# A change to a kernel

A Trainium2 kernel in raw Bass. Each change is traced through the code before it is run; then its result is given, and at the end why.

## The inputs

From the reference program:

~~~python
D_MODEL = 1024
BATCH = 1
SEQ = 256
DEPTH = 2
CHUNK = 64
Q_BLOCK = 128
EPS = 1e-6
ROPE_THETA = 10000.0
A_HEADS = D_MODEL // 128
A_DK = 64
A_DV = 64
B_HEADS = D_MODEL // 128
B_DH = 64
C_DH = 64
C_DV = 2 * C_DH
C_HEADS = D_MODEL // C_DV
N_GROUPS = 4
EXPERTS_PER_GROUP = 8
TOP_K_IN_GROUP = 2
D_EXPERT = D_MODEL // 2
N_EVEN = (DEPTH + 1) // 2
N_ODD = DEPTH // 2
_EVEN_COLS = (A_HEADS * A_DK, A_HEADS * A_DK, A_HEADS * A_DV, A_HEADS * A_DV,
              B_HEADS * B_DH, B_HEADS * B_DH, B_HEADS * B_DH, B_HEADS)
EVEN_IN = sum(_EVEN_COLS)
EVEN_SPLITS = tuple(int(c) for c in np.cumsum(_EVEN_COLS)[:-1])
EVEN_OUT = A_HEADS * A_DV + B_HEADS * B_DH
ODD_IN = C_HEADS * (2 * C_DH + 2 * C_DH + C_DV)
ODD_OUT = C_HEADS * C_DV
GRID_W = 64
CTX_LEN = 256
N_EVEN_2 = (DEPTH + 1) // 2
N_ODD_2 = DEPTH // 2
N_MOD = 6
D_FF = 4 * D_MODEL
HEAD_DIM = D_MODEL // 16
MLA_HEADS = 8
MLA_NOPE = HEAD_DIM
MLA_ROPE = HEAD_DIM // 2
MLA_V = HEAD_DIM
GQA_HEADS = 8
def setup_inputs(seed=0):
    out = dict(first_inputs(seed))
    for name, value in second_inputs(seed + 1).items():
        if name != "x":
            out[name + "_2"] = value
    return out
def setup_inputs(seed=0):
    import zlib
    import numpy as np
    out = dict(_drawn_inputs(seed))
    spreads = {}
    factors = {'hgrn_out_norm': 2.874,
     'fox_q_norm': 3.998,
     'fox_k_norm': 3.068,
     'diff_q_norm': 2.743,
     'diff_lambda_k2': 2.895,
     'norm1_g_2': 3.045,
     'norm2_g_2': 4.808,
     'a_q_a_g_2': 8.0,
     'a_kv_a_g_2': 8.0,
     'a_q_norm_g_2': 8.0,
     'a_k_norm_g_2': 8.0,
     'h_f_freq_2': 3.082,
     'final_g_2': 7.276,
     'h_conv_b_2': 5.323}
    for name, (base, spread) in spreads.items():
        noise = np.random.default_rng([zlib.crc32(name.encode()), seed]).standard_normal(out[name].shape)
        drawn = base * np.exp(spread * noise) if base else spread * noise
        out[name] = jnp.asarray(drawn.astype(out[name].dtype))
    for name, factor in factors.items():
        out[name] = (out[name] * factor).astype(out[name].dtype)
    return out
~~~

## The kernel

This version passes the check below. Parts that the changes do not touch are left out, as marked.

~~~python
from contextlib import ExitStack
import numpy as np
import concourse.bass as bass
from concourse import mybir
F32 = mybir.dt.float32
I32 = mybir.dt.int32
U32 = mybir.dt.uint32
ALU = mybir.AluOpType
ACT = mybir.ActivationFunctionType
AX_X = mybir.AxisListType.X
P = 128
D = 1024
S = 256
NT = S // P
KD = D // P
SLAB = 4096
# ... lines 17 to 22 stand in the diff
LAMBDA_INIT = 0.8 - 0.6 * float(np.exp(-0.3))
TWO_PI_HI = 6.28125
TWO_PI_LO = float(2 * np.pi - 6.28125)
# ... lines 26 to 33 left out
    out, at = {}, 0
# ... lines 35 to 40 left out
class Unit:
    def __init__(self, bank, before):
        self.bank, self.before = bank, before
    def later(self, n):
        return Unit(self.bank, self.before + n)
class Plan:
# ... lines 47 to 49 left out
        self.units = {}
        self.slabs = {}
        self.n_slabs = 0
        self.last_reader = {}
    def take(self, name, n=1, banks=None):
        for _ in range(n):
            b = self.next if banks is None else banks[len(self.units.get(name, [])) % len(banks)]
            if banks is None:
                self.next = (self.next + 1) % 8
            self.units.setdefault(name, []).append(Unit(b, self.filled[b]))
            self.filled[b] += 1
    def slab(self, name, last_unit):
        self.slabs.setdefault(name, []).append(self.n_slabs)
        self.last_reader[self.n_slabs] = last_unit
# ... lines 64 to 76 left out
    def experts(self, name):
        self.next = 0
        for _ in range(N_EXPERTS):
            self.take(name + ".gate", 2, (0, 1))
            self.take(name + ".up", 2, (2, 3))
            self.take(name + ".down", 4, (4, 5, 6, 7))
# ... lines 83 to 88 stand in the diff
            self.take(name + ".hidden", 2, (0, 1))
            self.take(name + ".out", 4, (4, 5, 6, 7))
            self.slab(name, self.units[name + ".hidden"][-1])
            self.slab(name, self.units[name + ".out"][-1])
def make_plan():
# ... lines 94 to 110 left out
    p.take("fox_kT", 4)
    p.heads("fox", 8, 1)
    p.take("turn.even_out", 4)
# ... lines 114 to 119 stand in the diff
    p.take("diff_qT", 8)
    p.take("diff_kT", 8)
    p.heads("diff", 8, 2)
    p.take("turn.odd_out", 4)
# ... lines 124 to 129 stand in the diff
    p.take("turn.ctx", 4)
    p.stream("mla_cq", 1, 2)
    p.stream("mla_ckv", 1, 4)
# ... lines 133 to 171 left out
    p.stream("mod1.gate2", 2, 1)
    p.mlp("mlp1")
    return p
# ... lines 175 to 190 stand in the diff
        inv = (f32(10000.0) ** (-np.arange(nf, dtype=f32) / f32(nf))).astype(f32)
        ang = (place[:, :, None] * inv[None, None]).astype(f32)
        parts = [g(ang).reshape(NT, P, 2 * nf).transpose(1, 0, 2).reshape(P, -1) for g in (np.cos, np.sin)]
        return np.concatenate(parts, 1)
# ... lines 195 to 204 left out
    bands = np.linspace(1e-4, 7, 8, dtype=f32)
    fw = w[:, None] * bands[None]
    feats = np.zeros((P, S), f32)
    feats[:17] = np.concatenate([t_norm[:, None], np.cos(fw), -np.sin(fw)], 1).T
# ... lines 209 to 215 stand in the diff
    U = plan.units
    K = plan.slabs
    ctx = ExitStack()
    with ctx:
        def sb(name, cols, dt=F32):
            return ctx.enter_context(nc.sbuf_tensor(name, [P, cols], dt))
        sems = {}
        def sem(name):
            if name not in sems:
                sems[name] = ctx.enter_context(nc.semaphore(name))
            return sems[name]
        ring = sb("ring", RING * SLAB)
# ... lines 228 to 247 stand in the diff
            at, width = ROWS[name]
            return rows[:, at:at + (n or width)]
        def col(name, i=0, n=1, p=P):
            return cols[0:p, COLS[name][0] + i:COLS[name][0] + i + n]
        def at(start, n):
            assert start + n <= N_ARENA, (start, n)
            return arena[:, start:start + n]
        def over(ap, shape, axis):
            return ap.unsqueeze(axis).to_broadcast(shape)
        bank_full = [sem(f"bank{b}_full") for b in range(8)]
        bank_drained = [sem(f"bank{b}_drained") for b in range(8)]
        slab_loaded = [sem(f"slab{r}_loaded") for r in range(RING)]
# ... lines 260 to 263 left out
        vec_step = sem("vec_step")
        act_step = sem("act_step")
        def full(eng, u):
# ... lines 267 to 283 stand in the diff
        hg_cum = at(EV + 3072, 1024)
        hg_i = at(EV + 4096, 1024).rearrange("p (t d) -> p t d", t=NT)
        hg_g = at(EV + 5120, 1024)
        fx_q = at(EV + 6144, 1024)
# ... lines 288 to 295 left out
        fx_qT = at(EV + 9216, 2048)
        fx_kT = at(EV + 11264, 2048)
        fx_T = at(EV + 5120, 1024)
        fx_L = at(EV + 6144, 1536)
# ... lines 300 to 315 stand in the diff
        c_wide = at(4096, 2048)
        shift, scale = at(6144, 1024), at(7168, 1024)
        shift_c, scale_c = at(8192, 1024), at(9216, 1024)
# ... lines 319 to 338 left out
        gate = at(6144, 1024)
        gate2 = at(8256, 1024)
        dft = at(0, 2048)
        cosT, sinT, icos, isin = [dft[:, 512 * i:512 * (i + 1)].rearrange("p (k f) -> p k f", k=NT) for i in range(4)]
        f_sum = at(2048, 2048)
# ... lines 344 to 351 stand in the diff
        y_im = xT[:, 0:2048]
        prod = [rows[:, 0:512], rows[:, 512:1024]]
        def dma_done(eng, name, n=1):
            eng.wait_ge(sem(name), 16 * n)
        s_sum, s_std, s_inv = stat[:, 0:32], stat[:, 32:64], stat[:, 64:96]
        eps_col, lam, neg_lam = stat[:, 96:97], stat[:, 97:98], stat[:, 98:99]
        lb_col, one_less_lb = stat[:, 100:104], stat[:, 104:108]
        neg_max = stat[:, 112:120].rearrange("p (a m g) -> p a m g", a=2, m=2)
        exp_sum = stat[:, 120:136].rearrange("p (a m g) -> p a m g", a=4, m=2)
        exp_inv = stat[:, 136:152].rearrange("p (a m g) -> p a m g", a=4, m=2)
# ... lines 362 to 367 stand in the diff
        CAUSAL = [(0, 0, P), (1, P, 2 * P)]
        W_IN = A["even_w_in"]
        def view_k(ap, k, n):
            return ap[:, 0:k * n].rearrange("p (k n) -> p k n", k=k)
# ... lines 372 to 395 left out
        def _(sp):
            def load(idx, src, turn=0, slab_idx=None):
                r = idx % RING
                if idx >= RING:
                    reader = plan.last_reader[idx - RING]
                    sp.wait_ge(bank_full[reader.bank], reader.before + 1)
                dst = slab_ap(idx)
                if len(src.shape) == 3:
                    dst = view_k(dst, src.shape[1], src.shape[2])
                    sp.dma_start(dst, src).then_inc(slab_loaded[r], 16)
                else:
                    sp.dma_start(dst[0:src.shape[0], 0:src.shape[1]], src).then_inc(slab_loaded[r], 16)
# ... lines 408 to 410 left out
            def expert_source(layer, e, which):
                w = (A["moe_w_gate"], A["moe_w_up"], A["moe_w_down"])[which]
                k = KD if which < 2 else 4
                return w[bass.ds(layer * N_EXPERTS + e, 1)].rearrange("a (k p) n -> p (a k) n", p=P)
            def experts(layer):
                name = f"moe{layer}"
# ... lines 417 to 430 stand in the diff
                    load(K[f"mlp{layer}"][2 * j], part(w1, 512 * j, 512))
                    load(K[f"mlp{layer}"][2 * j + 1],
                         w2[512 * j:512 * (j + 1), :].rearrange("(k p) n -> p k n", p=P))
# ... lines 434 to 450 left out
            sp.wait_ge(sem("result_ready"), 1)
            sp.dma_start(out.rearrange("(t p) d -> p t d", p=P), u3).then_inc(sem("stored"), 16)
            sp.wait_ge(sem("stored"), 16)
        @block.gpsimd
        def _(pool):
            def load(name, dst, src):
                pool.dma_start(dst, src).then_inc(sem(name), 16)
# ... lines 458 to 480 left out
            pool.wait_ge(sem("moe_done"), 2)
# ... lines 482 to 506 left out
            pool.wait_ge(bank_full[turned.bank], turned.before + 1)
# ... lines 508 to 518 left out
        def _(pe):
            mm = nc.tensor.matmul
            def claim(u):
                if u.before:
                    pe.wait_ge(bank_drained[u.bank], u.before)
            def tell(ins, u):
                ins.then_inc(bank_full[u.bank], 1)
# ... lines 526 to 634 left out
            for u in U["level128"]:
                drained(pe, u)
# ... lines 637 to 667 left out
            def moe(layer):
                name = f"moe{layer}"
                pe.wait_ge(normed, 2 * layer + 2)
# ... lines 671 to 675 left out
                for tile in range(NT):
                    for k in range(KD):
                        at_k = layer * 288 + k * 36
# ... lines 679 to 686 stand in the diff
                            idx = first + EXPERT_SLABS * e + w
                            pe.wait_ge(slab_loaded[idx % RING], i * 16 + 16 * (idx // RING + 1))
                            slab = view_k(slab_ap(idx), KD, 512)
                            for j, u in enumerate(units):
                                pe.wait_ge(bank_drained[u.bank], u.before)
# ... lines 692 to 698 left out
                        pe.wait_ge(slab_loaded[idx % RING], i * 16 + 16 * (idx // RING + 1))
                        for u in ups[1]:
                            pe.wait_ge(bank_drained[u.bank], u.before + 1)
                        slab = view_k(slab_ap(idx), 4, D)
                        for j in range(4):
                            u = U[name + ".down"][4 * e + j].later(i * 2)
                            pe.wait_ge(bank_drained[u.bank], u.before)
# ... lines 706 to 807 left out
            def mlp(layer):
                name = f"mlp{layer}"
                for j in range(8):
# ... lines 811 to 816 left out
                    slab = view_k(slab_ap(idx + 1), 4, D)
# ... lines 818 to 848 left out
            for n in range(2):
# ... lines 850 to 861 left out
                for j, u in enumerate(U[f"filter_dft{n}"]):
                    kind, ft, half = j // 4, j // 2 % 2, j % 2
                    claim(u)
                    pe.wait_ge(sem("filter_sums"), 2 * n + kind + 1)
                    table, src = ((cosT, f_sum), (sinT, f_diff))[kind]
# ... lines 867 to 884 left out
            for n in range(2):
                if n == 1:
                    pe.wait_ge(sem("hyena_y"), 4)
                for j, u in enumerate(U[f"dft{n}"]):
                    ft, half, kind = j // 4, j // 2 % 2, j % 2
# ... lines 890 to 920 left out
        def _(act):
            act_fn = nc.scalar.activation
            calls = [0]
            steps = [0]
            def link(ins):
                steps[0] += 1
                ins.then_inc(act_step, 1)
                act.wait_ge(act_step, steps[0])
# ... lines 929 to 933 left out
            def copy_out(u, dst, src, func=ACT.Copy):
                full(act, u)
                act_fn(dst, src, func).then_inc(bank_drained[u.bank], 1)
# ... lines 937 to 948 left out
            act_fn(lb_col, s_inv[:, 0:4], ACT.Sigmoid).then_inc(sem("lb_ready"), 1)
# ... lines 950 to 960 left out
            act_fn(hg_qh, hg_f, ACT.Ln).then_inc(sem("hgrn_logf"), 1)
            act.wait_ge(sem("fox_absf"), 1)
            link(act_fn(small[:, 464:480], small[:, 464:480], ACT.Exp))
            act_fn(small[:, 464:480], small[:, 464:480], ACT.Ln, bias=1.0).then_inc(sem("fox_softplus"), 1)
            for n in range(6):
                act.wait_ge(sem("hgrn_exponents"), n + 1)
                src, dst = at(0, 1024), at(1024, 1024)
                if n == len(HGRN_LEVELS):
                    act_fn(hg_kh, src, ACT.Exp, scale=-1.0).then_inc(sem("hgrn_exps"), 1)
                    act_fn(dst, src, ACT.Exp).then_inc(sem("hgrn_exps"), 1)
                else:
                    act_fn(dst, src, ACT.Exp).then_inc(sem("hgrn_exps"), 1)
# ... lines 973 to 998 left out
            def full_attend(name):
                for s in range(17):
                    if s < 16:
# ... lines 1002 to 1005 left out
                        act_fn(b2_P[:, (s % 2) * 512:(s % 2 + 1) * 512], banks[u.bank][:, :], ACT.Exp,
                               bias=neg_max[:, s % 2, 0, 0:1],
                               accum_out=exp_sum[:, s % 4, 0, 0:1]).then_inc(bank_drained[u.bank], 1)
# ... lines 1009 to 1013 left out
            masked_attend("fox", 1, fx_L, fx_T, "fox_exp")
            turn("turn.even_out", xT3)
            def moe(layer):
# ... lines 1017 to 1025 stand in the diff
                            up = U[name + ".up"][2 * e + j].later(i * 2)
                            act.wait_ge(bank_drained[up.bank], up.before)
                            act.wait_ge(bank_full[u.bank], u.before + 1)
                            act_fn(silu_g[:, j * 512:(j + 1) * 512], banks[u.bank][:, :], ACT.Silu)\
                                .then_inc(bank_drained[u.bank], 1)
# ... lines 1031 to 1037 left out
            act_fn(od_tab[:, 0:128], od_tab[:, 0:128], ACT.Sin).then_inc(sem("rope_ready"), 1)
            act.wait_ge(sem("lam_sums"), 1)
            act_fn(small[:, 480:482], small[:, 480:482], ACT.Exp).then_inc(sem("lam_exps"), 1)
# ... lines 1041 to 1049 left out
            act_fn(small[:, 464:480], small[:, 464:480], ACT.Silu).then_inc(sem("c_silu"), 1)
# ... lines 1051 to 1056 left out
            for j, u in enumerate(U["mla_ckv"]):
                full(act, u)
                link(act_fn(z_kr[:, j * 32:(j + 1) * 32], banks[u.bank][:, 256:288], ACT.Copy))
                act_fn(c_kv[:, j, :], banks[u.bank][:, 0:256], ACT.Copy).then_inc(bank_drained[u.bank], 1)
            for j, u in enumerate(U["gqa_q"]):
                copy_out(u, z_gq[:, j * 512:(j + 1) * 512], banks[u.bank][:, :])
            for j, u in enumerate(U["gqa_kv"]):
                full(act, u)
                link(act_fn(z_gk[:, j * P:(j + 1) * P], banks[u.bank][:, 0:P], ACT.Copy))
                act_fn(z_gv[:, j, :], banks[u.bank][:, P:2 * P], ACT.Copy).then_inc(bank_drained[u.bank], 1)
# ... lines 1067 to 1079 left out
            for j, u in enumerate(U["mla_kv"]):
                half, t = j // 4, j % 4
                src = banks[u.bank][:, :].rearrange("p (h d) -> p h d", h=4)
                full(act, u)
                link(act_fn(ml_k4[:, t, 4 * half:4 * half + 4, 0:64], src[:, :, 0:64], ACT.Copy))
                act_fn(ml_v[:, t, 4 * half:4 * half + 4, :], src[:, :, 64:P], ACT.Copy)\
                    .then_inc(bank_drained[u.bank], 1)
# ... lines 1087 to 1096 left out
            act_fn(small[:, 464:480], small[:, 464:480], ACT.Silu).then_inc(sem("c_silu"), 1)
            root(D, NT)
            turn("turn.n1_1", xT3)
            for i in range(3):
                act.wait_ge(sem("filter_angle"), i + 1)
                act_fn(f_h[0:64, :], at(10240, 256)[0:64, :], ACT.Sin).then_inc(sem("filter_h"), 1)
# ... lines 1103 to 1133 left out
        def _(dve):
# ... lines 1135 to 1139 left out
            def link(ins):
                steps[0] += 1
                ins.then_inc(vec_step, 1)
                dve.wait_ge(vec_step, steps[0])
            def drain(ins, u):
                ins.then_inc(bank_drained[u.bank], 1)
                dve.wait_ge(bank_drained[u.bank], u.before + 1)
            def tell(ins, name, count=None):
                told[name] = told.get(name, 0) + 1
                ins.then_inc(sem(name), 1)
                dve.wait_ge(sem(name), told[name])
# ... lines 1151 to 1172 left out
            def norm(src, dst, g):
# ... lines 1174 to 1177 left out
                for t in range(NT):
                    ins = v.scalar_tensor_tensor(d3[:, t], s3[:, t], s_inv[:, t:t + 1], g, ALU.mult, ALU.mult)
# ... lines 1180 to 1229 left out
            def rotate(x, groups, axes, nf, cos, sin, tmp):
                shape = [P, groups, axes, nf] if axes > 1 else [P, groups, nf]
# ... lines 1232 to 1253 left out
            def masked_attend(name, maps, mask, L, dv, o, done, combine=None):
                for s in range(10):
# ... lines 1256 to 1271 left out
                    if s >= 2:
# ... lines 1273 to 1278 left out
                        for t in range(NT):
                            dst = o[:, t, a * dv:(a + 1) * dv]
                            src = banks[u.bank][:, t * dv:(t + 1) * dv]
# ... lines 1282 to 1290 left out
            def full_attend(name, o):
                for s in range(18):
                    if s < 16:
                        u = U[name + ".logits"][s]
                        full(dve, u)
                        if s >= 2:
                            before = U[name + ".logits"][s - 2]
# ... lines 1298 to 1338 left out
            for j, u in enumerate(U["fox_k"]):
                full(dve, u)
                drain(v.tensor_copy(fx_k[:, j * 512:(j + 1) * 512], banks[u.bank][:, :]), u)
# ... lines 1342 to 1350 left out
            drain(v.tensor_copy(small[:, 480:496], banks[u.bank][:, 0:16]), u)
            link(v.memset(hg_qh, 0.0))
            link(v.memset(hg_kh, 0.0))
            for u in U["hgrn_q"]:
                drained(dve, u)
# ... lines 1356 to 1359 left out
            for n, L in enumerate(list(HGRN_LEVELS) + [None, P]):
# ... lines 1361 to 1364 left out
                if L:
                    blocks = lambda a: a.rearrange("p (b w l) -> p b w l", w=2, l=L)
                    first, second = (lambda a: blocks(a)[:, :, 0, :]), (lambda a: blocks(a)[:, :, 1, :])
# ... lines 1368 to 1383 left out
                for j, u in enumerate(U[name]):
                    full(dve, u)
                    src = banks[u.bank][:, :].rearrange("p (c t) -> p c t", c=4)
                    if L == P:
                        drain(v.tensor_copy(hg_P[:, 4 + j], src), u)
# ... lines 1389 to 1392 left out
                    if n == 0:
                        drain(v.tensor_tensor(dst, src, mask, ALU.mult), u)
                    else:
                        drain(v.scalar_tensor_tensor(t3, src, 3e38, mask, ALU.min, ALU.mult), u)
                        link(v.tensor_tensor(dst, dst, t3, ALU.add))
            for u in U["hgrn_g"]:
                drained(dve, u)
            for t, u in enumerate(U["hgrn_o"]):
                full(dve, u)
                drain(v.tensor_copy(expo[:, t * 512:(t + 1) * 512], banks[u.bank][:, :]), u)
# ... lines 1403 to 1416 left out
            def moe(layer):
                name = f"moe{layer}"
                norm_input()
                turn(f"turn.ffn{layer}", xT3)
                u = U[f"router{layer}"][0]
                full(dve, u)
# ... lines 1423 to 1468 stand in the diff
                            up_u = U[name + ".up"][2 * e + j].later(i * 2)
                            dve.wait_ge(bank_full[up_u.bank], up_u.before + 1)
                            dve.wait_ge(bank_drained[gate_u.bank], gate_u.before + 1)
                            last_down = U[name + ".down"][4 * e + 3].later(i * 2)
                            dve.wait_ge(bank_full[last_down.bank], last_down.before)
                            v.tensor_tensor(hidden[:, j * 512:(j + 1) * 512], silu_g[:, j * 512:(j + 1) * 512],
                                            banks[up_u.bank][:, :], ALU.mult).then_inc(bank_drained[up_u.bank], 1)
                        for j in range(4):
                            u = U[name + ".down"][4 * e + j].later(i * 2)
                            dve.wait_ge(bank_full[u.bank], u.before + 1)
                            dve.wait_ge(bank_drained[u.bank], u.before)
# ... lines 1480 to 1488 stand in the diff
            ang = od_tab[:, 0:128].rearrange("p (k t n) -> p k t n", k=2, t=NT)
            for kind in range(2):
                for t in range(NT):
                    link(v.tensor_scalar(ang[:, kind, t], row("inv_freq"), stat[:, 170 + t:171 + t], None, ALU.mult))
# ... lines 1493 to 1506 left out
            for i, (x, g) in enumerate(((od_q, "diff_q"), (od_k, "diff_k"))):
                for u in U["odd_in"][4 * i:4 * i + 4]:
                    drained(dve, u)
# ... lines 1510 to 1515 left out
            def combine(s):
# ... lines 1517 to 1521 left out
                for g, (c0, n) in enumerate(((0, P), (P, 2 * P))):
                    link(v.tensor_scalar(P0[:, c0:c0 + n], P0[:, c0:c0 + n], exp_inv[:, s % 4, 0, g:g + 1], None,
                                         ALU.mult))
                    ins = v.scalar_tensor_tensor(P0[:, c0:c0 + n], P1[:, c0:c0 + n], exp_inv[:, s % 4, 1, g:g + 1],
# ... lines 1526 to 1542 left out
            v.tensor_copy(stat[:, 160:161], g[:, 0:1]).then_inc(sem("gain_used"), 1)
            v.tensor_copy(stat[:, 161:162], u_buf[:, 0:1]).then_inc(normed, 1)
            turn("turn.n1_0", ctxT)
            turn("turn.ctx", xT3)
            for u in U["mla_cq"]:
                drained(dve, u)
            link(group_norm(z_cq, 2, 384, at(0, 768), row("mla_q_a")))
            for u in U["mla_ckv"]:
                drained(dve, u)
# ... lines 1552 to 1558 left out
            for u in U["gqa_q"]:
                drained(dve, u)
            link(v.tensor_scalar(row("gqa_q"), row("gqa_q"), 0.125, None, ALU.mult))
            link(group_norm(z_gq, 16, 64, at(0, 1024), row("gqa_q")))
            for u in U["gqa_kv"]:
                drained(dve, u)
# ... lines 1565 to 1771 left out
~~~

## The check

Each version is built for the chip and then run in the instruction-level simulator with its race detector on. The run must end, and the outputs must be finite and agree with the reference within bounds. A version can fail by a data race, a semaphore race, a deadlock, NaN or inf, wrong values, a read of memory that it has not written, or a refusal by the build. The simulator fills memory that was never written with NaN and refuses most reads of bytes that still belong to an earlier tile.

## Change 1, to the kernel above

~~~diff
--- before.py
+++ after.py
@@ -17,6 +17,8 @@
 RING = 6
 EPS = 1e-6
 N_EXPERTS = 32
+PAIRS = N_EXPERTS // 2
+SEATS = 64
 EXPERT_SLABS = 3
 HGRN_LEVELS = (64, 32, 16, 8)
 LAST_BLOCK = 8
@@ -83,6 +85,8 @@
             self.slab(name, self.units[name + ".gate"][-1])
             self.slab(name, self.units[name + ".up"][-1])
             self.slab(name, self.units[name + ".down"][-1])
+        for idx in self.slabs[name][-RING:]:
+            self.last_reader[idx] = self.units[name + ".down"][-1]
     def mlp(self, name):
         self.next = 0
         for _ in range(8):
@@ -114,6 +118,7 @@
     p.stream("even_out", 2, 2)
     p.take("turn.ffn0", 4)
     p.take("router0")
+    p.take("rank0")
     p.experts("moe0")
     p.take("turn.mix1", 4)
     p.stream("odd_in", 6, 2)
@@ -124,6 +129,7 @@
     p.stream("odd_out", 2, 2)
     p.take("turn.ffn1", 4)
     p.take("router1")
+    p.take("rank1")
     p.experts("moe1")
     p.stream("mod0.pre1", 4, 2)
     p.take("turn.n1_0", 4)
@@ -175,16 +181,15 @@
 def constants():
     f32 = np.float32
     s, t = np.meshgrid(np.arange(P), np.arange(P), indexing="ij")
-    resident = np.concatenate([np.eye(P), np.ones((P, 2 * P))], 1).astype(f32)
-    tri = (s <= t).astype(f32)
+    resident = np.concatenate([np.eye(P), np.ones((P, 2 * P)), np.broadcast_to(np.arange(SEATS), (P, SEATS)),
+                               s <= t], 1).astype(f32)
     low = np.where(t <= s, 0.0, -1e30)
     causal = np.concatenate([low, np.zeros((P, P)), low], 1)
     masks = [((t // (2 * L) == s // (2 * L)) & (t % (2 * L) >= L) & (s % (2 * L) < L)) for L in HGRN_LEVELS]
     masks.append((t // LAST_BLOCK == s // LAST_BLOCK) & (s <= t))
-    even = np.concatenate([tri, causal, *masks], 1).astype(f32)
+    even = np.concatenate([causal, *masks], 1).astype(f32)
     same = np.where(t // 64 <= s // 64, 0.0, -1e30)
     chunks = np.concatenate([same, np.zeros((P, P)), same], 1).astype(f32)
-    iota = np.broadcast_to(np.arange(8, dtype=f32), (P, 8))
     tok = np.arange(S)
     place = np.stack([tok // 64, tok % 64], 1).astype(f32)
     def rope(nf):
@@ -209,7 +214,7 @@
     deltas = np.abs(np.linspace(np.log(1e-2) / 1.5, np.log(1e-2) / 0.3, D, dtype=f32))
     window = np.exp(-t_norm[:, None] * deltas[None]).astype(f32)
     inv_freq = (f32(10000.0) ** (-np.arange(32, dtype=f32) / f32(32))).astype(f32)
-    return {"resident": np.concatenate([resident, iota], 1), "even_tables": even, "chunk_mask": chunks,
+    return {"resident": resident, "even_tables": even, "chunk_mask": chunks,
             "rope2d": rope2d, "dft": dft, "feats": feats, "window": window, "inv_freq": inv_freq}
 def build(nc, A, out):
     plan = make_plan()
@@ -228,20 +233,22 @@
         h = sb("h", NT * D)
         xT = sb("xT", KD * S)
         gain = sb("gain", 2 * D)
-        resident = sb("resident", 3 * P + 8)
+        resident = sb("resident", 4 * P + SEATS)
         rows = sb("rows", N_ROWS)
         cols = sb("cols", N_COLS)
         routers = sb("routers", 2 * KD * 36)
         w_fox_f = sb("w_fox_f", KD * 8)
-        stat = sb("stat", 192)
+        stat = sb("stat", 176)
         small = sb("small", 512)
-        N_ARENA = 19104
+        N_ARENA = 18920
         arena = sb("arena", N_ARENA)
         banks = [ctx.enter_context(nc.psum_tensor(f"bank{b}", [P, 512], F32)) for b in range(8)]
         ident = resident[:, 0:P]
         ones = resident[:, P:2 * P]
         ones256 = resident[:, P:3 * P]
+        seats = resident[:, 3 * P:3 * P + SEATS]
         iota8 = resident[:, 3 * P:3 * P + 8]
+        tri = resident[:, 3 * P + SEATS:4 * P + SEATS]
         h3 = h[:, :].rearrange("p (t d) -> p t d", t=NT)
         xT3 = xT[:, :].rearrange("p (k s) -> p k s", k=KD)
         def row(name, n=None):
@@ -267,17 +274,27 @@
             eng.wait_ge(bank_full[u.bank], u.before + 1)
         def drained(eng, u):
             eng.wait_ge(bank_drained[u.bank], u.before + 1)
+        def moe_unit(layer, bank, nth, i):
+            kind, j = ((".gate", 0), (".gate", 1), (".up", 0), (".up", 1), (".down", 0), (".down", 1), (".down", 2),
+                       (".down", 3))[bank]
+            first = U[f"moe{layer}{kind}"][j]
+            assert first.bank == bank
+            return Unit(bank, i * 2 + (first.before + nth))
+        def short_path(eng, layer):
+            eng.wait_ge(sem("counted"), layer + 1)
+            most = eng.alloc_register(f"most{layer}")
+            eng.reg_load(most, most_tokens[0:1, layer:layer + 1])
+            return eng.If_lt(most, SEATS + 1)
         def slab_ap(idx):
             r = idx % RING
             return ring[:, r * SLAB:(r + 1) * SLAB]
         u_buf = at(0, 2048)
         u3 = u_buf.rearrange("p (t d) -> p t d", t=NT)
         scratch = at(2048, 2048)
-        even_tables = at(4096, 128 + 384 + 640)
-        tri = even_tables[:, 0:128]
-        causal = even_tables[:, 128:512]
-        level_mask = [even_tables[:, 512 + 128 * i:640 + 128 * i] for i in range(5)]
-        EV = 4096 + 1152
+        even_tables = at(4096, 384 + 640)
+        causal = even_tables[:, 0:384]
+        level_mask = [even_tables[:, 384 + 128 * i:512 + 128 * i] for i in range(5)]
+        EV = 4096 + 1024
         hg_f = at(EV, 1024)
         hg_q = at(EV + 1024, 1024)
         hg_k = at(EV + 2048, 1024)
@@ -300,16 +317,26 @@
         att_P = at(0, 2048)
         silu_g = at(4096, 1024)
         hidden = at(5120, 1024)
-        comb = at(6144, 64).rearrange("p (t e) -> p t e", t=NT)
+        comb = at(6720, 2 * 34).rearrange("p (t e) -> p t e", t=NT)
+        rank = at(6788, 2 * 34).rearrange("p (t e) -> p t e", t=NT)
+        routed = at(6856, 64).rearrange("p (t e) -> p t e", t=NT)
+        sel = at(6920, 256).rearrange("p (t c) -> p t c", t=NT)
+        weighted = at(7176, 256).rearrange("p (t c) -> p t c", t=NT)
+        weightedT = at(7432, 256)
+        seated = at(7688, 1024).rearrange("p (k c) -> p k c", k=KD)
+        pair_silu = at(8712, 512).rearrange("p (e c) -> p e c", e=2)
+        pair_hidden = at(9224, 512).rearrange("p (e c) -> p e c", e=2)
+        pair_yT = at(9736, 1024).rearrange("p (k c) -> p k c", k=KD)
+        pair_y = at(10760, 1024)
         route = at(6208, 512)
         mlp_y = at(6208, 2048).rearrange("p (t d) -> p t d", t=NT)
         chunk_mask = at(4096, 384)
         od_q = at(4480, 2048)
         od_k = at(6528, 2048)
         od_v = at(8576, 2048).rearrange("p (t d) -> p t d", t=NT)
-        od_tab = at(10624, 256)
-        od_qT = at(10880, 4096)
-        od_kT = at(14976, 4096)
+        od_tab = small[:, 0:256]
+        od_qT = at(10624, 4096)
+        od_kT = at(14720, 4096)
         od_L = at(2048, 1536)
         od_T = at(4480, 1024)
         od_o = at(6528, 2048).rearrange("p (t d) -> p t d", t=NT)
@@ -344,8 +371,8 @@
         window = at(4096, 2048)
         h4 = at(6144, 4096)
         f_norm = rows[:, 0:1024]
-        spectra = at(10912, 8192)
-        hy_x = [at(2048, 2048), at(4096, 2048), at(8864, 2048)]
+        spectra = at(10728, 8192)
+        hy_x = [at(2048, 2048), at(4096, 2048), at(8680, 2048)]
         z_pad = at(6144, 2064)
         conv = rows[:, 0:1024]
         y_re = at(6144, 2048)
@@ -362,6 +389,7 @@
         route_logf = small[:, 448:464]
         pos_tile = ctx.enter_context(nc.sbuf_tensor("pos_tile", [P, NT], I32))
         od_o_flat = at(6528, 2048)
+        most_tokens = ctx.enter_context(nc.sbuf_tensor("most_tokens", [P, 2], I32))
         c_kv = z_ckv.rearrange("p (t d) -> p t d", t=4)
         f_h = small[:, 0:256]
         f_diff = h4[:, 0:2048]
@@ -417,14 +445,25 @@
                 first = K[name][0]
                 for j in range(RING):
                     load(first + j, expert_source(layer, j // EXPERT_SLABS, j % EXPERT_SLABS))
-                with sp.Fori(1, N_EXPERTS // 2) as i:
-                    for j in range(RING):
-                        reader = plan.last_reader[first + j]
-                        sp.wait_ge(bank_full[reader.bank], (i - 1) * 2 + reader.before + 1)
-                        dst = slab_ap(first + j)
-                        src = expert_source(layer, i * 2 + j // EXPERT_SLABS, j % EXPERT_SLABS)
-                        sp.dma_start(view_k(dst, src.shape[1], src.shape[2]), src)\
-                            .then_inc(slab_loaded[(first + j) % RING], 16)
+                def next_pair(i, j):
+                    dst = slab_ap(first + j)
+                    src = expert_source(layer, i * 2 + j // EXPERT_SLABS, j % EXPERT_SLABS)
+                    sp.dma_start(view_k(dst, src.shape[1], src.shape[2]), src)\
+                        .then_inc(slab_loaded[(first + j) % RING], 16)
+                with short_path(sp, layer):
+                    with sp.Fori(1, PAIRS) as i:
+                        for j in range(RING):
+                            e, which = j // EXPERT_SLABS, j % EXPERT_SLABS
+                            bank, nth = ((4 + 2 * e, 0), (5 + 2 * e, 0), (e, 1))[which]
+                            reader = moe_unit(layer, bank, nth, i - 1)
+                            sp.wait_ge(bank_full[bank], reader.before + 1)
+                            next_pair(i, j)
+                with sp.Else():
+                    with sp.Fori(1, PAIRS) as i:
+                        for j in range(RING):
+                            reader = plan.last_reader[first + j]
+                            sp.wait_ge(bank_full[reader.bank], (i - 1) * 2 + reader.before + 1)
+                            next_pair(i, j)
             def mlp(layer):
                 w1, w2 = A["mlp_w1"][layer], A["mlp_w2"][layer]
                 for j in range(8):
@@ -679,8 +718,82 @@
                         last = mm(banks[u.bank][:, tile * 36:(tile + 1) * 36], tokens(k, tile),
                                   routers[:, at_k:at_k + 36], start=(k == 0), stop=(k == KD - 1))
                 tell(last, u)
+                u = U[f"rank{layer}"][0]
+                claim(u)
+                pe.wait_ge(sem("routed"), layer + 1)
+                dst = banks[u.bank]
+                mm(dst[:, 0:32], tri, routed[:, 0], start=True, stop=True)
+                mm(dst[:, 32:64], ones, routed[:, 0], start=True, stop=False)
+                mm(dst[:, 32:64], tri, routed[:, 1], start=False, stop=True)
+                mm(dst[:, 64:96], ones, routed[:, 0], start=True, stop=False)
+                tell(mm(dst[:, 64:96], ones, routed[:, 1], start=False, stop=True), u)
+                with short_path(pe, layer):
+                    moe_short(layer)
+                with pe.Else():
+                    moe_dense(layer)
+            def moe_short(layer):
+                first = K[f"moe{layer}"][0]
+                def enter(u):
+                    pe.wait_ge(bank_drained[u.bank], u.before)
+                    return banks[u.bank]
+                def slab_of(i, j, k, n):
+                    idx = first + j
+                    pe.wait_ge(slab_loaded[idx % RING], i * 16 + 16 * (idx // RING + 1))
+                    return view_k(slab_ap(idx), k, n)
+                with pe.Fori(0, PAIRS) as i:
+                    pe.wait_ge(sem(f"seats{layer}"), i + 1)
+                    for t in range(NT):
+                        u = moe_unit(layer, t, 0, i)
+                        tell(nc.tensor.transpose(enter(u)[:, 0:P], weighted[:, t, :], ident), u)
+                    gathered = [moe_unit(layer, 2 + j, 0, i) for j in range(2)]
+                    for j, u in enumerate(gathered):
+                        dst = enter(u)
+                        for c in range(4):
+                            k = 4 * j + c
+                            for t in range(NT):
+                                last = mm(dst[:, c * P:(c + 1) * P], u3[:, t, k * P:(k + 1) * P], sel[:, t, :],
+                                          start=(t == 0), stop=(t == 1))
+                        tell(last, u)
+                    for u in gathered:
+                        drained(pe, u)
+                    for e in range(2):
+                        for w in range(2):
+                            slab = slab_of(i, EXPERT_SLABS * e + w, KD, 512)
+                            u = moe_unit(layer, 4 + 2 * e + w, 0, i)
+                            dst = enter(u)
+                            for f in range(4):
+                                for k in range(KD):
+                                    last = mm(dst[:, f * SEATS:(f + 1) * SEATS], slab[:, k, f * P:(f + 1) * P],
+                                              seated[:, k, e * SEATS:(e + 1) * SEATS], start=(k == 0), stop=(k == KD - 1))
+                            tell(last, u)
+                    for e in range(2):
+                        slab = slab_of(i, EXPERT_SLABS * e + 2, 4, D)
+                        drained(pe, moe_unit(layer, 5 + 2 * e, 0, i))
+                        u = moe_unit(layer, e, 1, i)
+                        dst = enter(u)
+                        for k in range(KD):
+                            for f in range(4):
+                                last = mm(dst[:, k * SEATS:(k + 1) * SEATS], slab[:, f, k * P:(k + 1) * P],
+                                          pair_hidden[:, e, f * SEATS:(f + 1) * SEATS], start=(f == 0), stop=(f == 3))
+                        tell(last, u)
+                    for e in range(2):
+                        drained(pe, moe_unit(layer, e, 1, i))
+                    for j in range(2):
+                        u = moe_unit(layer, 2 + j, 1, i)
+                        dst = enter(u)
+                        for c in range(4):
+                            last = nc.tensor.transpose(dst[:, c * P:(c + 1) * P], pair_yT[:, 4 * j + c, :], ident)
+                        tell(last, u)
+                    for j in range(2):
+                        drained(pe, moe_unit(layer, 2 + j, 1, i))
+                    for j in range(4):
+                        u = moe_unit(layer, 4 + j, 1, i)
+                        tell(mm(enter(u)[:, :], weightedT[:, (j // 2) * P:(j // 2 + 1) * P],
+                                pair_y[:, (j % 2) * 512:(j % 2 + 1) * 512], start=True, stop=True), u)
+            def moe_dense(layer):
+                name = f"moe{layer}"
                 first = K[name][0]
-                with pe.Fori(0, N_EXPERTS // 2) as i:
+                with pe.Fori(0, PAIRS) as i:
                     for e in range(2):
                         ups = [[x.later(i * 2) for x in U[name + kind][2 * e:2 * e + 2]] for kind in (".gate", ".up")]
                         for w, units in enumerate(ups):
@@ -1017,9 +1130,37 @@
                 name = f"moe{layer}"
                 root(D, NT)
                 turn(f"turn.ffn{layer}", xT3)
-                act.wait_ge(sem("route_exp_in"), layer + 1)
+                act.wait_ge(sem("routed"), layer + 1)
                 act_fn(route[:, 64:64 + 2 * 8], route[:, 64:64 + 2 * 8], ACT.Exp).then_inc(sem("route_exp_out"), 1)
-                with act.Fori(0, N_EXPERTS // 2) as i:
+                with short_path(act, layer):
+                    moe_short(layer)
+                with act.Else():
+                    moe_dense(layer)
+            def moe_short(layer):
+                def out_of(u, dst, src, func=ACT.Copy):
+                    act.wait_ge(bank_full[u.bank], u.before + 1)
+                    act_fn(dst, src, func).then_inc(bank_drained[u.bank], 1)
+                with act.Fori(0, PAIRS) as i:
+                    for t in range(NT):
+                        u = moe_unit(layer, t, 0, i)
+                        out_of(u, weightedT[:, t * P:(t + 1) * P], banks[u.bank][:, 0:P])
+                    for j in range(2):
+                        u = moe_unit(layer, 2 + j, 0, i)
+                        out_of(u, seated[:, 4 * j:4 * j + 4, :], banks[u.bank][:, :].rearrange("p (k c) -> p k c", k=4))
+                    for e in range(2):
+                        u = moe_unit(layer, 4 + 2 * e, 0, i)
+                        act.wait_ge(bank_drained[5 + 2 * e], moe_unit(layer, 5 + 2 * e, 0, i).before)
+                        out_of(u, pair_silu[:, e, :], banks[u.bank][:, 0:4 * SEATS], ACT.Silu)
+                    for e in range(2):
+                        u = moe_unit(layer, e, 1, i)
+                        out_of(u, pair_yT[:, :, e * SEATS:(e + 1) * SEATS],
+                               banks[u.bank][:, :].rearrange("p (k c) -> p k c", k=KD))
+                    for j in range(2):
+                        u = moe_unit(layer, 2 + j, 1, i)
+                        out_of(u, pair_y[:, j * 512:(j + 1) * 512], banks[u.bank][:, :])
+            def moe_dense(layer):
+                name = f"moe{layer}"
+                with act.Fori(0, PAIRS) as i:
                     for e in range(2):
                         for j in range(2):
                             u = U[name + ".gate"][2 * e + j].later(i * 2)
@@ -1423,46 +1564,90 @@
                 lg = route[:, 256:328]
                 drain(v.tensor_copy(lg, banks[u.bank][:, 0:72]), u)
                 best, place = route[:, 0:8], route[:, 16:24].bitcast(U32)
-                padded, sel, group_hot = route[:, 32:40], route[:, 40:48], route[:, 128:136]
+                padded, picked = route[:, 32:40], route[:, 40:48]
                 ex = route[:, 64:80].rearrange("p (t n) -> p t n", t=NT)
-                keep = route[:, 336:400]
+                keep = [route[:, 336 + 32 * t:368 + 32 * t] for t in range(NT)]
+                both = route[:, 400:408]
+                link(v.memset(padded, -1e30))
+                link(v.memset(route[:, 64:80], 0.0))
+                link(v.memset(comb[:, :, 32:34], 0.0))
+                link(v.memset(rank[:, :, 32:34], -1.0))
                 for t in range(NT):
                     g4 = lg[:, t * 36:t * 36 + 4]
-                    link(v.memset(padded, -1e30))
                     link(v.tensor_copy(padded[:, 0:4], g4))
                     link(v.max(best, padded))
                     link(v.max_index(place, best, padded))
                     link(v.tensor_copy(route[:, 24:32], place))
-                    hot = keep[:, t * 32:t * 32 + 4]
+                    hot = keep[t][:, 0:4]
                     link(v.tensor_scalar(hot, iota8[:, 0:4], route[:, 24:25], None, ALU.is_equal))
                     link(v.tensor_scalar(ex[:, t, 0:4], g4, best[:, 0:1], None, ALU.subtract))
                     e3 = lg[:, t * 36 + 4:t * 36 + 36].rearrange("p (g e) -> p g e", g=4)
-                    link(v.tensor_scalar(sel, e3[:, 0], hot[:, 0:1], None, ALU.mult))
+                    link(v.tensor_scalar(picked, e3[:, 0], hot[:, 0:1], None, ALU.mult))
                     for g in range(1, 4):
-                        link(v.scalar_tensor_tensor(sel, e3[:, g], hot[:, g:g + 1], sel, ALU.mult, ALU.add))
-                    link(v.max(best, sel))
-                    link(v.max_index(place, best, sel))
+                        link(v.scalar_tensor_tensor(picked, e3[:, g], hot[:, g:g + 1], picked, ALU.mult, ALU.add))
+                    link(v.max(best, picked))
+                    link(v.max_index(place, best, picked))
                     link(v.tensor_copy(route[:, 24:32], place))
                     link(v.tensor_tensor(ex[:, t, 4:5], best[:, 1:2], best[:, 0:1], ALU.subtract))
-                    link(v.memset(ex[:, t, 5:8], 0.0))
                     for r in range(2):
-                        link(v.tensor_scalar(keep[:, t * 32 + 8 + 8 * r:t * 32 + 16 + 8 * r], iota8,
-                                             route[:, 24 + r:25 + r], None, ALU.is_equal))
-                tell(v.tensor_copy(route[:, 12:13], route[:, 0:1]), "route_exp_in")
+                        link(v.tensor_scalar(keep[t][:, 8 + 8 * r:16 + 8 * r], iota8, route[:, 24 + r:25 + r], None,
+                                             ALU.is_equal))
+                    link(v.tensor_tensor(both, keep[t][:, 8:16], keep[t][:, 16:24], ALU.add))
+                    link(v.tensor_tensor(routed[:, t].rearrange("p (g e) -> p g e", g=4), over(hot, [P, 4, 8], 2),
+                                         over(both, [P, 4, 8], 1), ALU.mult))
+                tell(v.tensor_copy(route[:, 12:13], route[:, 0:1]), "routed")
                 dve.wait_ge(sem("route_exp_out"), layer + 1)
                 for t in range(NT):
-                    k = keep[:, t * 32:t * 32 + 32]
-                    hot = k[:, 0:4]
+                    hot = keep[t][:, 0:4]
                     link(v.tensor_reduce(route[:, 80:81], ex[:, t, 0:4], AX_X, ALU.add))
                     link(v.tensor_scalar(route[:, 81:82], ex[:, t, 4:5], 1.0, None, ALU.add))
                     link(v.reciprocal(route[:, 82:84], route[:, 80:82]))
                     link(v.tensor_tensor(route[:, 84:85], route[:, 82:83], route[:, 83:84], ALU.mult))
                     link(v.tensor_tensor(route[:, 85:86], route[:, 84:85], ex[:, t, 4:5], ALU.mult))
-                    link(v.tensor_scalar(sel, k[:, 8:16], route[:, 84:85], None, ALU.mult))
-                    link(v.scalar_tensor_tensor(sel, k[:, 16:24], route[:, 85:86], sel, ALU.mult, ALU.add))
-                    for g in range(4):
-                        link(v.tensor_scalar(comb[:, t, 8 * g:8 * g + 8], sel, hot[:, g:g + 1], None, ALU.mult))
-                with dve.Fori(0, N_EXPERTS // 2) as i:
+                    link(v.tensor_scalar(both, keep[t][:, 8:16], route[:, 84:85], None, ALU.mult))
+                    link(v.scalar_tensor_tensor(both, keep[t][:, 16:24], route[:, 85:86], both, ALU.mult, ALU.add))
+                    link(v.tensor_tensor(comb[:, t, 0:32].rearrange("p (g e) -> p g e", g=4), over(hot, [P, 4, 8], 2),
+                                         over(both, [P, 4, 8], 1), ALU.mult))
+                u = U[f"rank{layer}"][0]
+                full(dve, u)
+                ps = banks[u.bank]
+                link(v.tensor_tensor(rank[:, :, 0:32], ps[:, 0:64].rearrange("p (t e) -> p t e", t=NT), routed, ALU.mult))
+                link(v.tensor_scalar(rank[:, :, 0:32], rank[:, :, 0:32], -1.0, None, ALU.add))
+                drain(v.tensor_reduce(route[:, 14:15], ps[:, 64:96], AX_X, ALU.max), u)
+                tell(v.tensor_copy(most_tokens[:, layer:layer + 1], route[:, 14:15]), "counted")
+                with short_path(dve, layer):
+                    moe_short(layer)
+                with dve.Else():
+                    moe_dense(layer)
+                for j in range(4):
+                    drained(dve, U[name + ".down"][-4 + j])
+                tell(v.tensor_copy(stat[:, 164:165], stat[:, 163:164]), "moe_done")
+            def moe_short(layer):
+                def take_seats(i):
+                    for e in range(2):
+                        for t in range(NT):
+                            c = slice(e * SEATS, (e + 1) * SEATS)
+                            r, w = (x[:, t, bass.ds(i * 2 + e, 1)] for x in (rank, comb))
+                            v.tensor_scalar(sel[:, t, c], seats, r, None, ALU.is_equal)
+                            last = v.tensor_scalar(weighted[:, t, c], seats, r, w, ALU.is_equal, ALU.mult)
+                    last.then_inc(sem(f"seats{layer}"), 1)
+                take_seats(0)
+                with dve.Fori(0, PAIRS) as i:
+                    for e in range(2):
+                        up, gate_u = moe_unit(layer, 5 + 2 * e, 0, i), moe_unit(layer, 4 + 2 * e, 0, i)
+                        dve.wait_ge(bank_full[up.bank], up.before + 1)
+                        dve.wait_ge(bank_drained[gate_u.bank], gate_u.before + 1)
+                        v.tensor_tensor(pair_hidden[:, e, :], pair_silu[:, e, :], banks[up.bank][:, 0:4 * SEATS],
+                                        ALU.mult).then_inc(bank_drained[up.bank], 1)
+                    take_seats(i + 1)
+                    for j in range(4):
+                        u = moe_unit(layer, 4 + j, 1, i)
+                        dve.wait_ge(bank_full[u.bank], u.before + 1)
+                        dst = h3[:, j // 2, (j % 2) * 512:(j % 2 + 1) * 512]
+                        v.tensor_tensor(dst, dst, banks[u.bank][:, :], ALU.add).then_inc(bank_drained[u.bank], 1)
+            def moe_dense(layer):
+                name = f"moe{layer}"
+                with dve.Fori(0, PAIRS) as i:
                     for e in range(2):
                         for j in range(2):
                             gate_u = U[name + ".gate"][2 * e + j].later(i * 2)
@@ -1480,9 +1665,6 @@
                             dst = h3[:, j // 2, (j % 2) * 512:(j % 2 + 1) * 512]
                             v.scalar_tensor_tensor(dst, banks[u.bank][:, :], comb[:, j // 2, bass.ds(i * 2 + e, 1)],
                                                    dst, ALU.mult, ALU.add).then_inc(bank_drained[u.bank], 1)
-                for j in range(4):
-                    drained(dve, U[name + ".down"][-4 + j])
-                tell(v.tensor_copy(stat[:, 164:165], stat[:, 163:164]), "moe_done")
             moe(0)
             norm_input()
             link(v.tensor_copy(stat[:, 170:172], pos_tile[:, :]))
~~~

### Trace

1. Hunks in order.
- Constants: `PAIRS` is 16 and `SEATS` is 64.
- Plan: the last six expert slabs get `.down[-1]` as `last_reader`, and `rank0`/`rank1` units are taken.
- Tables: `tri` moves from the even tables into `resident`, and `iota` becomes the first 8 of 64 seat numbers.
- Sizes: `resident` 392→576, `stat` 192→176, arena 19104→18920.
- Helpers: `moe_unit` and `short_path`.
- Arena: `EV` drops by 128, new pair buffers are added, `od_tab` goes to `small`, and `spectra` and `hy_x[2]` move down.
- Allocation: `most_tokens`.
- SP: two refill loops.
- PE: rank matmuls, `moe_short`, `moe_dense`.
- ACT: a branch and `moe_short`.
- DVE: a rewritten router, rank, `counted`, `take_seats`, `moe_short`.

2. Space. Columns change by +184 − 184 − 16 + 2 = −14 words per partition, so the total shrinks. `resident` holds eye 0:128, ones 128:384, seats 384:448, tri 448:576, and the slices `3 * P + SEATS:4 * P + SEATS` match. `od_kT` ends at 14720+4096 = 18816. `spectra` ends at 10728+8192 = 18920, equal to `N_ARENA`. `hy_x[2]` ends at 10728, where `spectra` starts.

3. Overlap of the new buffers. In order they run: route 6208–6720, comb –6788, rank –6856, routed –6920, sel –7176, weighted –7432, weightedT –7688, seated –8712, pair_silu –9224, pair_hidden –9736, pair_yT –10760, pair_y –11784. They are disjoint, and clear of `silu_g`/`hidden` (4096–6144) and `u_buf` (0–2048). In layer 1 `od_o` lay at 6528–8576. Its transposes precede the projection, the residual and the norm that lead to the router, so its readers are done. Other users of `small[:, 0:256]`, of `stat` past 176 and of 8208–8864 may stand in left-out lines; of the printed ones, `f_h`, `small[:, 448:]` and `stat[:, 170:172]` do not conflict.

4. Router. Is any scratch stale after the memsets moved out of the tile loop? `padded` gets −1e30 once and only columns 0:4 are rewritten. `ex` is zeroed once and each tile writes 0:5. `keep[t]` is 32 wide with 0:4, 8:16 and 16:24 used. `both` at 400:408 lies after keep's end at 400. Every step is linked, and the last one raises `routed`. ACT and PE both wait `layer + 1`. Closed.

5. Rank. With `lhsT=tri`, the output at t sums routed[s] for s ≤ t, an inclusive count. Tile 1 adds all of tile 0 through `ones`. Columns 64:96 hold totals. Does a later `start=True` damage earlier columns of the bank? The Trainium skill's PSUM page says first_mm clears bits, not data, and each group here is finished before the next starts. DVE multiplies by `routed` and subtracts 1: an absent token gets −1, the first gets 0. Columns 32:34 are memset to −1 in rank and to 0 in comb. Each tensor_tensor has one PSUM input. The maximum goes to `most_tokens` as int32, then `counted` rises to layer+1, and every reader waits for it before `reg_load`.

6. Does waiting on `counted` deadlock? SP loads the first six slabs before that wait. PE raises the rank bank before it; ACT's exponent comes before it and needs only `routed`; DVE needs `route_exp_out` and the rank bank. There is no cycle.

7. Bank counts. The dense path fills each bank twice a pair. In the short path bank 0 and 1 serve a weight transpose and a down product; banks 2, 3 a gather and an output transpose; banks 4–7 gate/up and a final product. That is two fills and two drains each. For bank 7 with base b: i=0 uses b and b+1; i=7 uses b+14 and b+15; i=15 uses b+30 and b+31. The plan's `.down[-1]` is the 32nd fill, before b+31. The closing `drained` waits and the SP waits after the layer agree on both branches.

8. SP refill, short path. For i=1, j=0 the reader is bank 4, nth 0, trip 0: the gate of e=0, which reads slab 0. j=1 gives bank 5 (up), j=2 gives bank 0 nth 1 (down); j=3..5 give banks 6, 7 and 1. Each slot gains 16 per trip, and PE waits `i * 16 + 16 * (idx // RING + 1)`. At i=15 that counts the fifteenth refill. The following stream waits on `.down[-1]`, after all slab reads. The dense loop uses the first six readers, whose entries are unchanged, since 96 slabs separate the ends.

9. PE reads of ACT and DVE data. `seated` waits on banks 2 and 3 drained at nth 0. `weightedT` is covered by `enter(u)` of bank e at nth 1, which needs the nth 0 drain. `pair_hidden` waits on bank 5+2e; `pair_yT` on banks 0, 1 at nth 1; `pair_y` on banks 2, 3 at nth 1. Every bank rewrite passes `enter`, so no PE write meets an engine read of that bank.

10. Overwrites by the next trip. Can `take_seats(i + 1)` change `sel` or `weighted` under PE? DVE has first waited for bank 7 full at nth 0 of trip i; matmuls complete in program order per the tensor engine page of the Trainium skill, so transposes and gathers are done. ACT's writes of `weightedT`, `seated`, `pair_yT` and `pair_y` each follow a next-trip bank fill that PE issues after the old reads. `pair_silu` is guarded by `act.wait_ge(bank_drained[5 + 2 * e], ...before)`, both drains of the prior trip. `pair_hidden` waits on the next up fill. The h3 add of trip i follows the bank fill, which PE entered only after the previous add drained.

11. Drain increments by two engines. Banks 4 and 6 are drained first by ACT, then by DVE. The final product enters only after the ACT drain, so DVE's increment cannot precede it. ACT's next one follows a PE claim of DVE's. No wait can be met by the wrong one.

12. Tail and seats count. `take_seats(16)` reads columns 32 and 33 of 34, in bounds and initialized. It raises seats to 17 while PE's last wait is 16, so the surplus is harmless. DVE adds follow it before `moe_done`, and later rewrites of the area go through DVE.

13. Mathematics. Gather gives [d, seat]. Gate gives four feature blocks of 64 seats, 256 columns. Down gives eight d blocks of 64, 512 columns. Transposes give [2·64 seats, d]. The final product with `weightedT[:, t*P...]` gives [token, 512], and banks 4–7 map to (tile, half) as `j // 2`, `j % 2`. Empty seats give zero. With at most 64 tokens per expert none is dropped; more takes the dense branch, whose `comb` stride is handled by the 3-D view.

14. The printed lines leave no fault standing. The riskiest new access is the overwrite of `sel`/`weighted` one pair ahead, closed by `dve.wait_ge(bank_full[up.bank], up.before + 1)`. The remaining doubt is `od_tab` in `small` and the moved arena ends, whose neighbours are partly left out. The forecast is a pass.

Verdict before the run: it passes the check (chance of passing: 77 in 100).

### Result

The version passed the check.

## Why change 1 passed

A near version was refused by the build:

~~~text
AssertionError: ran out of SBUF while allocating tensor most_tokens (dt.int32[128, 2]); need 8B, have 24B (base=229320, top=229344)
  line 1950, in kernel: build(nc, args, out)
  line 391, in build: most_tokens = ctx.enter_context(nc.sbuf_tensor("most_tokens", [P, 2], I32))
~~~

From that version to this one:

~~~diff
--- before.py
+++ after.py
@@ -239,5 +239,5 @@
         routers = sb("routers", 2 * KD * 36)
         w_fox_f = sb("w_fox_f", KD * 8)
-        stat = sb("stat", 192)
+        stat = sb("stat", 176)
         small = sb("small", 512)
         N_ARENA = 18920
@@ -283,5 +283,6 @@
         def short_path(eng, layer):
             eng.wait_ge(sem("counted"), layer + 1)
-            most = eng.value_load(most_tokens[0:1, layer:layer + 1], min_val=0, max_val=S)
+            most = eng.alloc_register(f"most{layer}")
+            eng.reg_load(most, most_tokens[0:1, layer:layer + 1])
             return eng.If_lt(most, SEATS + 1)
         def slab_ap(idx):
~~~

The tightest place was SBUF space. The new tables cost 736 B per partition in `resident` (392 to 576 columns), and `N_ARENA` going from 19104 to 18920 returns exactly 736 B. That leaves nothing for `most_tokens`. The line that pays for it is `stat = sb("stat", 176)`, which frees 64 B.

The near version kept 192 and stopped at `most_tokens`: "need 8B, have 24B (base=229320, top=229344)". The message refuses 8 B with 24 B left. Likely the start is rounded up to a multiple of 32, since 229320 = 7166 × 32 + 8 and the next multiple is 229344, the top itself. With 64 B less the base is 229256; rounded to 229280, the tensor ends at 229288. The deciding limit comes from the message; the rounding is inferred from it.

The near version also used `eng.value_load` with bounds where this one uses `eng.reg_load`. Its build ended in the allocation, before any branch was built, so that difference is not run.

In the program itself, the early `take_seats(i + 1)` holds because DVE first waits for bank 7's up fill. PE issues that fill after the transposes and gathers that read `sel` and `weighted`. The Trainium skill's tensor engine page has matmuls complete in program order.

On a chip. No chip run of this version is shown, and a pass in the simulator leaves that open.

The trace in hindsight. The forecast was right. Step 2 decided it on space with "−14 words per partition". That payload sum is correct (56 B), but it names neither the 24 B left at the top nor the rounding; on the likely 32 B rounding the end falls by 32 B, from 229320 to 229288. Step 8 says "since 96 slabs separate the ends": 96 is the total, and 84 lie between the first six and the last six; its conclusion stands. Step 12's "later rewrites of the area go through DVE" rested on left-out lines. The pass settles, for this check, the doubts of steps 3 and 14 about `od_tab` in `small`, `stat` past 176 and the moved arena ends.

To carry over. When a change adds a tiny tensor to a nearly full SBUF, total the bytes each resized buffer gives and takes, and allow for the new tensor's start being rounded up, not just its own 8 bytes.
